# A change to a kernel

A Trainium2 kernel in raw Bass. Each change is traced through the code before it is run; then its result is given, and at the end why.

## The inputs

From the reference program:

~~~python
D_MODEL = 1024
BATCH = 1
SEQ = 256
DEPTH = 1
GRID_W = 64
CTX_LEN = 256
N_HEADS = 4
D_KEY = D_MODEL // 2
D_VAL = D_MODEL
HEAD_K = D_KEY // N_HEADS
HEAD_V = D_VAL // N_HEADS
DECAY_RANK = 16
DECAY_TAU = 16.0
CHUNK = 64
D_CONV = D_MODEL
CONV_W = 3
D_FF = ((-(-8 * D_MODEL // 3)) + 255) // 256 * 256
EPS = 1e-6
IN_SPLITS = (D_KEY, D_KEY, D_VAL, D_VAL, 2 * DECAY_RANK, D_CONV, D_CONV, D_CONV, D_MODEL, D_MODEL)
N_IN = sum(IN_SPLITS)
Q_BLOCK = 128
D_FF_2 = 2816
FFN_RES_WEIGHT = 0.5
ADA_SUBLAYERS = 3
ADA_WIDTH = ADA_SUBLAYERS * 3 * D_MODEL
MLA_HEADS = 8
MLA_Q_RANK = 256
MLA_KV_RANK = 128
MLA_NOPE = 64
MLA_ROPE = 32
MLA_V = 64
ROPE_THETA = 10000.0
CA_HEADS = 8
CA_HEAD_DIM = 64
CA_LEFT_CHUNKS = 8
CA_BAND = CA_LEFT_CHUNKS + 1
MAX_REL_DIST = 256
CA_WIDTH = CA_HEADS * CA_HEAD_DIM
MLA_OUT_WIDTH = MLA_HEADS * MLA_V
W_IN_COLS = MLA_Q_RANK + MLA_KV_RANK + MLA_ROPE + 3 * CA_WIDTH + 2 * D_MODEL
NEG_INF = -1e30
_drawn_inputs = setup_inputs
def setup_inputs(seed=0):
    out = dict(first_inputs(seed))
    for name, value in second_inputs(seed + 1).items():
        if name != "x":
            out[name + "_2"] = value
    return out
def setup_inputs(seed=0):
    import zlib
    import numpy as np
    out = dict(_drawn_inputs(seed))
    spreads = {}
    factors = {'ctx': 2.909,
     'c_ctx': 4.092,
     'b_ada': 4.261,
     'g_mix': 6.292,
     'w_dec_up': 3.168,
     'b_dec': 38.377,
     'g_head': 64.0,
     'g_ffn': 29.118,
     'g_final': 2.794,
     'mla_q_norm_2': 8.0,
     'mla_kv_norm_2': 3.252,
     'rel_bias_2': 4.617,
     'ffn2_norm_2': 3.999}
    for name, (base, spread) in spreads.items():
        noise = np.random.default_rng([zlib.crc32(name.encode()), seed]).standard_normal(out[name].shape)
        drawn = base * np.exp(spread * noise) if base else spread * noise
        out[name] = __import__('jax').numpy.asarray(drawn.astype(out[name].dtype))
    for name, factor in factors.items():
        out[name] = (out[name] * factor).astype(out[name].dtype)
    return out
~~~

## The kernel

This version passes the check below. Parts that the changes do not touch are left out, as marked.

~~~python
import math
from contextlib import ExitStack
import concourse.bass as bass
from concourse import mybir
F32 = mybir.dt.float32
F32R = mybir.dt.float32r
U32 = mybir.dt.uint32
I32 = mybir.dt.int32
ALU = mybir.AluOpType
ACT = mybir.ActivationFunctionType
AX = mybir.AxisListType
P = 128
D = 1024
T = 256
TT = T // P
KD = D // P
EPS = 1e-6
H1, HK, HV = 4, 128, 256
RANK = 16
CH = 64
NC = T // CH
DFF = 2816
NF = DFF // 256
H2 = 8
NOPE, ROPE, VD = 64, 32, 64
HR = ROPE // 2
QH = NOPE + ROPE
NEG = -1e30
QR, KVR = 256, 128
UC = 256
# ... lines 31 to 41 left out
N1, N2, NFF = len(P1), len(P2), 3 * NF
BASE_P1 = 0
BASE_FFN = [N1, N1 + NFF, N1 + 2 * NFF + N2]
# ... lines 45 to 47 left out
GLA_U0, GLA_U1 = P1.index(("cb", 0)), P1.index(("conv_out", 3))
TOKEN_MAJOR = ("v", "g", "mix_out", "ql", "kl", "cv", "out2")
def unit_banks(base, plan):
    banks, held, before = [], {}, []
# ... lines 52 to 54 left out
        elif kind in DUAL:
            b = [4, 5] if n % 2 == 0 else [6, 7]
        elif kind in ("uq", "ukv"):
            b = [0, 1, 2, 3]
        elif kind in ("bra", "brb"):
# ... lines 60 to 83 left out
for _kind in ("mla", "ca"):
    JOBS += [(_kind, 0, (0, 2, 4, 6)), (_kind, 0, (1, 3, 5, 7))]
# ... lines 86 to 107 stand in the diff
        def sb(name, shape, dt=F32):
            return ctx.enter_context(nc.sbuf_tensor(name, shape, dt))
        def sem(name):
            return ctx.enter_context(nc.semaphore(name))
        X = sb("X", [P, TT, D])
# ... lines 113 to 115 left out
        ada_raw = sb("ada_raw", [P, KD, UC])
# ... lines 117 to 145 left out
        c3 = cols(KD, 3)
        shift = cols(2, KD)
        scale = cols(2, KD)
        ss = cols(16)
        rstd = cols(16)
        oss = cols(8)
        orstd = cols(8)
# ... lines 153 to 157 left out
        acc = at(0, 20 * UC)
# ... lines 159 to 171 left out
        qT1 = at3(40, H1, T)
        kT1 = at3(44, H1, T)
        siga = at3(40, KD, T)
        kTc = at3(48, H1, T)
        Bc = at(52, 512)
        Dm = at(54, 512)
        q_in = at(56, 512)
        k_in = at(58, 512)
        k_out = at(60, 512)
        q_out = at(62, 512)
# ... lines 182 to 213 left out
        k_ctx = at(64, 512)
        cav = at3(68, TT, 512)
        U = at(72, 2048)
# ... lines 217 to 240 left out
        act_chain = sem("act_chain")
        dve_chain = sem("dve_chain")
# ... lines 243 to 248 stand in the diff
        vec_in = sem("vec_in")
        x_in = [sem("x_in0"), sem("x_in1")]
# ... lines 251 to 272 left out
        hlo_done = sem("hlo_done")
        zd_mm = sem("zd_mm")
        z_abs = sem("z_abs")
        z_log = sem("z_log")
        z_min = sem("z_min")
        la_done = sem("la_done")
        scan_done = sem("scan_done")
        ex_done = sem("ex_done")
        kc_done = sem("kc_done")
        dm_done = sem("dm_done")
        eq_done = sem("eq_done")
        qk_done = sem("qk_done")
# ... lines 285 to 292 left out
        osq_done = sem("osq_done")
        orstd_done = sem("orstd_done")
# ... lines 295 to 344 left out
        evac_sem = {"act": act_evac, "dve": dve_evac}
        def ring(u):
# ... lines 347 to 366 stand in the diff
            return w.rearrange("(k p) n -> p k n", p=P)[:, :, c0:c0 + n]
        def unit_source(kind, n):
            w1, w2 = a["w_in"][0], a["w_in_2"][0]
            first = {"dd": (w1, DD0), "k": (w1, K0), "v": (w1, V0), "q": (w1, Q0), "g": (w1, G0), "cb": (w1, CB0),
# ... lines 371 to 393 left out
        def _(sp):
            def load_unit(u, kind, n):
                src, k, w = unit_source(kind, n)
                if u >= RING:
                    sp.wait_ge(lo_ready, u - RING + 1)
                dst = raw[ring(u)][:, 0:k * w].rearrange("p (k w) -> p k w", k=k)
# ... lines 400 to 406 stand in the diff
                u0 = BASE_FFN[f]
                w_in = w_in.rearrange("(k p) n -> p k n", p=P)
                w_out = w_out.rearrange("(k p) n -> p k n", p=P)
                def load(u, i, src, k):
                    sp.wait_ge(lo_ready, lin(3, i, u - RING + 1))
# ... lines 412 to 417 left out
                def step(i, m):
                    load(u0 + 2, i, w_in[:, :, piece(UC, i, UC, UC)], KD)
                    load(u0 + 3, i, w_in[:, :, piece(UC, i, DFF + UC, UC)], KD)
                    load(u0 + 4, i, w_out[:, piece(2, i, 0, 2), :], 2)
                    if f < 2:
# ... lines 423 to 430 stand in the diff
                feed_forward_steps(sp, f, step)
                load(u0 + 3 * NF - 1, 0, w_out[:, 2 * (NF - 1):2 * NF, :], 2)
            for s, name in enumerate(("c", "c_ctx", "c_2")):
                src = a[name] if name == "c_ctx" else a[name].rearrange("o n -> (o n)")
                sp.dma_start(craw[:, s, :], src.rearrange("(p k) -> p k", k=KD)).then_inc(c_in, 16)
            for j in range(8):
                if j == 2:
                    for name, r0 in VEC.items():
                        v = a[name]
                        n = math.prod(v.shape) // P
                        src = bass.AP(tensor=v.tensor, offset=0, ap=[[P, n], [1, P]])
                        sp.dma_start(vrows[r0:r0 + n, :], src).then_inc(vec_in, 16)
                    for name, r0, n in (("b_ada", 0, 48), ("b_ada_2", 48, 72)):
                        src = bass.AP(tensor=a[name].tensor, offset=0, ap=[[P, n], [1, P]])
                        sp.dma_start(brows[r0:r0 + n, :], src).then_inc(vec_in, 16)
                sp.dma_start(ada0[j], a["w_ada"][0].rearrange("(p k) n -> p k n", k=KD)[:, :, UC * j:UC * j + UC])\
                    .then_inc(start_ada[j], 16)
                if j == 3:
                    sp.dma_start(ctxX, a["ctx"].rearrange(tok, p=P)).then_inc(x_in[0], 16)
# ... lines 450 to 460 stand in the diff
            if stop >= 2:
                load_ffn(0)
                sp.wait_ge(x_ready, 2)
                for q, name in enumerate(("g_final", "final_norm_2")):
                    if q == 0:
                        sp.dma_start(finrow[q], a[name].partition_broadcast(P)).then_inc(fin_in, 16)
                rb = a["rel_bias_2"]
                sp.dma_start(U, bass.AP(tensor=rb.tensor, offset=129 * H2, ap=[[H2, P], [1, T * H2]])).then_inc(u_in, 16)
                sp.dma_start(posi.bitcast(I32), a["positions_2"].rearrange("o (t p) -> p (o t)", p=P),
                             allow_slow_non_contiguous=True).then_inc(pos_in, 16)
            if stop >= 3:
                load_ffn(1)
# ... lines 473 to 483 stand in the diff
                sp.dma_start(finrow[1], a["final_norm_2"].partition_broadcast(P)).then_inc(fin_in, 16)
            if stop < 5:
# ... lines 486 to 488 left out
            for t in range(TT):
                if stop >= 5:
                    sp.wait_ge(out_done, t + 1)
                    sp.dma_start(yv[:, t, :], XN[:, t, :]).then_inc(stored, 16)
                else:
                    sp.wait_ge(x_ready, 2 * stop)
                    sp.dma_start(yv[:, t, :], X[:, t, :]).then_inc(stored, 16)
            sp.wait_ge(stored, 32)
# ... lines 497 to 510 left out
        def gla_pass(g):
            d, p = divmod(g, 2)
            return d, p, [c if d == 0 else NC - 1 - c for c in range(NC)]
        def pair3(v):
            return v.rearrange("p (h t) -> p h t", h=2)
        @block.gpsimd
        def _(pool):
            n_chain = [0]
            def link(ins):
                n_chain[0] += 1
                ins.then_inc(pool_chain, 1)
                pool.wait_ge(pool_chain, n_chain[0])
            def root(dst, src, width):
                link(nc.gpsimd.tensor_scalar(dst, src, 1.0 / width, EPS, ALU.mult, ALU.add))
                return nc.gpsimd.tensor_tensor(dst, dst, mhalf[:, 0:dst.shape[1]], ALU.pow)
# ... lines 526 to 529 left out
            def norm(n):
                for t in range(TT):
                    c = 2 * n + t
                    pool.wait_ge(sq_done, c + 1)
                    root(rstd[:, c:c + 1], ss[:, c:c + 1], D).then_inc(rstd_done, 1)
            def full_norm(q):
                for t in range(TT):
# ... lines 537 to 542 stand in the diff
                                    pattern=[[-1, P]], channel_multiplier=1).then_inc(ident_done, 1)
            norm(0)
# ... lines 545 to 554 left out
            link(nc.gpsimd.affine_select(out=causal[0][:, CH:P], in_=causal[0][:, CH:P], compare_op=ALU.is_ge,
                                         fill=0.0, base=-CH, pattern=[[0, CH]], channel_multiplier=1))
            link(nc.gpsimd.affine_select(out=causal[1][:, 0:CH], in_=causal[1][:, 0:CH], compare_op=ALU.is_ge,
                                         fill=0.0, base=CH - 1, pattern=[[0, CH]], channel_multiplier=-1))
# ... lines 559 to 578 stand in the diff
            pool.wait_ge(on_done, 8)
            gate_bias(0)
            for n in range(4):
                pool.wait_ge(act_evac, EV1[P1.index(("gb", n))][1])
                y = yT[:, 2 * n:2 * n + 2, :]
# ... lines 584 to 592 left out
                    ins = nc.gpsimd.memset(inv[:, f:f + 1], float(10000.0 ** (-2.0 * f / ROPE)))
                ins.then_inc(inv_done, 1)
# ... lines 595 to 603 stand in the diff
                full_norm(1)
        @block.scalar
        def _(act):
            n_chain = [0]
            def link(ins):
                n_chain[0] += 1
                ins.then_inc(act_chain, 1)
                act.wait_ge(act_chain, n_chain[0])
            def run(o, i, f=ACT.Copy, **kw):
                return nc.scalar.activation(o, i, f, **kw)
            def split(u, i=0):
# ... lines 615 to 617 left out
                if not isinstance(i, int) or u + 3 * i >= RING:
                    act.wait_ge(unit_used, lin(3, i, u - RING + 1))
                run(whi[ring(u)][:], raw[ring(u)][:]).then_inc(hi_ready, 1)
            def squares(n):
                for t in range(TT):
# ... lines 623 to 628 left out
                    src = (ctxX if n == 0 else X)[:, t, :]
                    run(junk, src, ACT.Square, accum_out=ss[:, 2 * n + t:2 * n + t + 1]).then_inc(sq_done, 1)
            def modulate(n):
# ... lines 632 to 634 left out
                for b in range(5):
                    g = 4 * n + b
                    if b < 4:
                        act.wait_ge(tr_done, g + 1)
                        for kk in range(2):
                            k = 2 * b + kk
                            ins = run(h[:, k, :], bank[norm_bank(n, b)][:, kk * T:kk * T + T], ACT.Identity,
                                      bias=shift[:, s, k:k + 1], scale=scale[:, s, k:k + 1])
# ... lines 643 to 646 left out
            def evac1(u):
                kind, n = P1[u]
                eng, count = EV1[u]
# ... lines 650 to 656 left out
                elif kind == "k":
                    run(kT1[:, two, :], b3[0])
                    run(kTc[:, two, :], b3[1]).then_inc(act_evac, 1)
                elif kind == "v":
                    run(v_l[:, :, UC * n:UC * n + UC], b3[0])
                    run(v_c[:, :, UC * n:UC * n + UC], b3[1]).then_inc(act_evac, 1)
                elif kind == "q":
                    run(qT1[:, two, :], b3[0], scale=float(HK) ** -0.5).then_inc(act_evac, 1)
# ... lines 665 to 686 left out
            def gla(slot):
# ... lines 688 to 690 left out
                d, p, order = gla_pass(g)
                if r == 0:
                    for s, E in ((0, k_ctx), (1, k_out)):
                        act.wait_ge(zd_mm, 2 * g + s + 1)
                        for h in range(2):
                            col = VEC["b_dec"] + H1 * d + 2 * p + h
# ... lines 697 to 724 stand in the diff
            def head_squares():
                act.wait_ge(o_mm, 1)
                for t in range(TT):
# ... lines 728 to 732 left out
                    ins.then_inc(osq_done, 1)
            def ffn(f):
                u0, n0 = BASE_FFN[f], NF * f
                def silu(i, u, b):
                    act.wait_ge(unit_used, lin(3, i, u + 1))
                    run(sF, bank[b][:], ACT.Silu).then_inc(silu_done, 1)
                def high(i, m):
                    act.wait_ge(prod_done, lin(1, i, n0 + 1))
                    run(hidden_part(B_hi, m), hF).then_inc(fhi_done, 1)
                def step(i, m):
                    silu(i, u0, 4) if m else silu(0, u0 + 1, 0)
                    split(u0 + 3, i)
                    high(i, m)
                    split(u0 + 4, i)
                    split(u0 + 5, i)
# ... lines 748 to 754 left out
            def second():
# ... lines 756 to 759 left out
                def evac2(n2):
# ... lines 761 to 776 left out
                    if kind == "cv":
                        run(cav[:, :, UC * n:UC * n + UC], b3).then_inc(act_evac, 1)
# ... lines 779 to 784 left out
                    if kind == "ukv":
                        for t in range(TT):
                            for x in range(2):
                                src = bank[2 * t + x][:].rearrange("p (h d) -> p h d", h=4)
                                run(kf[:, t, 4 * x:4 * x + 4, 0:NOPE], src[:, :, 0:NOPE])
                                dst = vm[:, t, 4 * x * VD:(4 * x + 4) * VD].rearrange("p (h d) -> p h d", h=4)
# ... lines 791 to 799 left out
                for n2 in range(N2):
# ... lines 801 to 813 left out
                    for half in range(2):
                        g = head_group(n2, half)
                        if g is not None:
                            act.wait_ge(qk_tr, g + 1)
                            dst = (qT2 if g < 4 else kT2)[0:QH, 2 * (g % 4):2 * (g % 4) + 2, :]
                            run(dst, bank[6 + g % 2][0:QH, :].rearrange("p (h t) -> p h t", h=2)).then_inc(qk_sb, 1)
                        slot = job_slot(n2, half)
                        if slot is not None and slot < NJ:
                            j = slot
                            kind, t, heads = JOBS[j]
                            K = P * (t + 1)
# ... lines 825 to 898 left out
        def _(pe):
# ... lines 900 to 923 left out
            def norm(n):
                src = norm_source(n)
                for t in range(TT):
                    pe.wait_ge(xn_done, 2 * n + t + 1)
                    for b in range(4):
# ... lines 929 to 934 left out
                        for kk in range(2):
                            k = 2 * b + kk
                            c = T * kk + P * t
                            ins = nc.tensor.transpose(bank[norm_bank(n, b)][:, c:c + P], src[:, t, P * k:P * k + P],
                                                      ident)
                        if t == TT - 1:
# ... lines 941 to 947 stand in the diff
                    ins = mm(bank[6 + x][:], ones[:], acc[:, c:c + 512], True, True)
                ins.then_inc(gr_mm, 1)
# ... lines 950 to 956 stand in the diff
                            ins = mm(bank[b][:, KD * x + k:KD * x + k + 1], acc[:, c:c + P], one, True, True)
                    ins.then_inc(as_mm, 1)
            def wait_banks(u, before, ev):
                for v in before:
                    eng, count = ev[v]
                    pe.wait_ge(evac_sem[eng], count)
            def gla(slot):
# ... lines 964 to 968 left out
                d, p, order = gla_pass(g)
# ... lines 970 to 981 left out
                if r == 3:
                    for s, src in ((0, pair3(k_ctx)), (1, pair3(k_out))):
# ... lines 984 to 990 stand in the diff
                                ins = nc.tensor.transpose(bank[6 + s][:, c:c + P], src[:, h, P * t:P * t + P], ident)
                        ins.then_inc(kt_tr, 1)
                if r == 4:
                    pe.wait_ge(kt_sb, 2 * g + 1)
                    for h in range(2):
                        c = HV * (2 * p + h)
                        for t in range(TT):
                            ins = mm(bank[6][:, HV * h:HV * h + HV], k_tokc[:, t, h, :], v_c[:, t, c:c + HV],
# ... lines 999 to 1004 stand in the diff
                                js = CH * c + CH // 2 * x
                                i0, ni = (CH * c, CH) if x == d else (js, CH // 2)
                                r0, c0 = js % P, P * (2 * (c // 2) + h) + i0 % P
                                ins = mm(bank[7][r0:r0 + CH // 2, c0:c0 + ni], k3[:, h, js:js + CH // 2],
# ... lines 1009 to 1019 left out
            def scan_step(g, n):
                d, p, order = gla_pass(g)
# ... lines 1022 to 1027 stand in the diff
                             S[n % 2][:, h, :], False, True, skip_group_check=True)
                if g == 3 and n == 3:
# ... lines 1030 to 1036 left out
            def ffn(f):
                u0, n0 = BASE_FFN[f], NF * f
                def up(u, i, b, parts=None):
                    pe.wait_ge(lo_ready, lin(3, i, u + 1))
# ... lines 1041 to 1044 left out
                def down(u, i, m, first, last):
                    pe.wait_ge(lo_ready, lin(3, i, u + 1))
                    pe.wait_ge(flo_done, lin(1, i, n0 + 1))
# ... lines 1048 to 1061 left out
                def step(i, m):
                    pe.wait_ge(prod_done, lin(1, i, n0 + 1))
                    up(u0 + 2, i, 4)
                    up(u0 + 3, i, 5)
                    down(u0 + 4, i, m, False, False)
# ... lines 1067 to 1070 left out
                pe.wait_ge(prod_done, n0 + 1)
# ... lines 1072 to 1075 left out
            def second():
                def job(slot):
                    if slot < NJ:
                        kind, t, heads = JOBS[slot]
                        K = P * (t + 1)
# ... lines 1081 to 1188 left out
            def after_half(n2, half, job, out_group):
                g = head_group(n2, half)
                if g is not None:
# ... lines 1192 to 1200 left out
                    src = qf if g < 4 else kf
# ... lines 1202 to 1236 left out
            for u, (kind, n) in enumerate(P1):
# ... lines 1238 to 1250 left out
                for half in range(2):
                    w0 = None
                    first = {"conv_out": (vlo_done, 0), "gla_out": (onlo_done, 0), "mix_out": (mglo_done, 0)}
# ... lines 1254 to 1286 left out
        def _(dve):
            n_chain = [0]
            def link(ins):
                n_chain[0] += 1
                ins.then_inc(dve_chain, 1)
                dve.wait_ge(dve_chain, n_chain[0])
            def tt(o, x, y, op):
                return nc.vector.tensor_tensor(o, x, y, op)
# ... lines 1295 to 1302 left out
            def split(u, i=0):
                if isinstance(i, int) and u + 3 * i >= LIMIT:
                    return
                dve.wait_ge(hi_ready, lin(3, i, u + 1))
                rest(wlo[ring(u)][:], raw[ring(u)][:], whi[ring(u)][:]).then_inc(lo_ready, 1)
            def adapt(n, i, dst, blk):
                s = 0 if blk == 0 else 2
# ... lines 1310 to 1316 stand in the diff
                    ins.then_inc(ada_mac, 1)
            def columns(n, b, gain, bias0, src):
                dve.wait_ge(as_mm, max(1, n))
                for s in src:
# ... lines 1321 to 1335 left out
            def norm(n):
                src, dst = (ctxX if n == 0 else X), norm_source(n)
                for t in range(TT):
                    c = 2 * n + t
                    dve.wait_ge(rstd_done, c + 1)
                    ts(dst[:, t, :], src[:, t, :], rstd[:, c:c + 1], None, ALU.mult).then_inc(xn_done, 1)
            def norm_low(n):
                h, (hi, lo) = norm_fp32(n), norm_dest(n)
                for b in range(4):
                    dve.wait_ge(hhi_done, 4 * n + b + 1)
                    k = slice(2 * b, 2 * b + 2)
                    rest(lo[:, k, :], h[:, k, :], hi[:, k, :]).then_inc(hlo_done, 1)
            def evac1(u):
# ... lines 1349 to 1352 left out
                if kind == "ch":
# ... lines 1354 to 1374 left out
                    tt(uS, cbS, yS, ALU.mult).then_inc(v_done, 1)
# ... lines 1376 to 1378 left out
                elif kind == "g":
# ... lines 1380 to 1387 left out
                    tt(o, o, T1.rearrange("p (t d) -> p t d", t=TT), ALU.mult).then_inc(gt_done, 1)
# ... lines 1389 to 1392 left out
                elif kind == "gla_out":
                    T = (T0, T1)[n % 2]
                    T3 = T.rearrange("p (m t) -> p m t", m=2)
                    dve.wait_ge(unit_used, u + 1)
                    tt(T3, b3, siga[:, two, :], ALU.mult).then_inc(dve_evac, 1)
                    dve.wait_ge(dve_evac, EV1[u][1])
                    dve.wait_ge(yb_done, n + 1)
                    tt(T3, T3, yT[:, two, :], ALU.add).then_inc(mg_done, 1)
# ... lines 1401 to 1404 left out
            def residual(u, n, b, count, old):
                T = (T0, T1)[n % 2].rearrange("p (t d) -> p t d", t=TT)
# ... lines 1407 to 1411 left out
                tt(T, bank[b][:].rearrange("p (t d) -> p t d", t=TT), g, ALU.mult).then_inc(dve_evac, 1)
# ... lines 1413 to 1417 left out
            def gla(slot):
                g, r = divmod(slot, 8)
                if g >= 4:
                    return
                d, p, order = gla_pass(g)
# ... lines 1423 to 1434 stand in the diff
                        if s == 0:
                            M3, R3 = pair3(M), pair3(Dm)
                            for h in range(2):
# ... lines 1438 to 1440 left out
                                else:
                                    ins = nc.vector.tensor_tensor_scan(R3[:, h, :], ones256, M3[:, h, :], 0.0,
                                                                       ALU.mult, ALU.add)
                        elif d == 0:
                            ins = nc.vector.tensor_tensor_scan(Bc, msk64, M, 0.0, ALU.mult, ALU.add)
# ... lines 1446 to 1461 stand in the diff
                    dve.wait_ge(sc_mm, g + 1)
                    m = causal[d].bitcast(U32).unsqueeze(1).to_broadcast([P, 4, P])
                    s4 = scT.rearrange("p a b c -> p (a b) c")
                    if p == 0:
                        link(nc.vector.memset(scT.rearrange("p a b c -> p (a b c)"), 0.0))
                    nc.vector.copy_predicated(s4, m, bank[7][:].rearrange("p (a c) -> p a c", a=4))\
                        .then_inc(sc_ready, 1)
# ... lines 1469 to 1474 stand in the diff
                        j = NC * h + c
                        ins = stt(S[(n + 1) % 2][:, h, :], S[n % 2][:, h, :], decay[:, j:j + 1],
                                  bank[6 + c % 2][:, HV * h:HV * h + HV], ALU.mult, ALU.add)
                    ins.then_inc(s_ready, 1)
            def norm_heads():
                dve.wait_ge(gh_in, 16)
                for t in range(TT):
                    dve.wait_ge(orstd_done, t + 1)
                    for h in range(H1):
                        stt(on[:, t, HV * h:HV * h + HV], bank[2 * t + h // 2][:, HV * (h % 2):HV * (h % 2) + HV],
                            orstd[:, 4 * t + h:4 * t + h + 1], ghb, ALU.mult, ALU.mult).then_inc(on_done, 1)
            def ffn(f):
                u0, n0 = BASE_FFN[f], NF * f
                def product(i, b):
                    dve.wait_ge(silu_done, lin(1, i, n0 + 1))
                    if i != 0 or n0:
                        dve.wait_ge(flo_done, lin(1, i, n0))
                    tt(hF, sF, bank[b][:], ALU.mult).then_inc(prod_done, 1)
                def low(i, m):
                    dve.wait_ge(fhi_done, lin(1, i, n0 + 1))
                    rest(hidden_part(B_lo, m), hF, hidden_part(B_hi, m)).then_inc(flo_done, 1)
                def step(i, m):
                    product(i, 5 if m else 1)
                    split(u0 + 3, i)
                    low(i, m)
                    split(u0 + 4, i)
                    if f < 2:
                        n1 = NADA1 + NADAF * f
                        if isinstance(i, int):
                            dst = acc[:, UC * (NADAF * f + i):UC * (NADAF * f + i) + UC]
# ... lines 1505 to 1510 stand in the diff
                feed_forward_steps(dve, f, step)
                product(NF - 1, 5)
                split(u0 + 3 * NF)
                low(NF - 1, NF - 1)
# ... lines 1515 to 1520 left out
                for t in range(TT):
                    if t == 0:
                        dve.wait_ge(half_down, f + 1)
                    else:
                        dve.wait_ge(unit_used, u0 + 3 * NF)
# ... lines 1526 to 1550 left out
            def second():
# ... lines 1552 to 1564 left out
                ts(nrd, nrd, -1.0, math.pi / 2, ALU.mult, ALU.add).then_inc(ang_done, 1)
                def evac2(n2):
# ... lines 1567 to 1580 left out
                    if kind == "brb":
# ... lines 1582 to 1587 left out
                        for x in range(2):
                            k = slice(4 * n + 2 * x, 4 * n + 2 * x + 2)
                            tt(siga2[:, k, :], siga2[:, k, :], sigb2[:, k, :], ALU.add).then_inc(mg_done, 1)
# ... lines 1591 to 1615 left out
                def job(j):
# ... lines 1617 to 1625 left out
                    else:
                        bias = U.rearrange("p (k h) -> p h k", h=H2)[:, heads[0]:heads[0] + 2 * nh - 1:2, 0:K][:, :, ::-1]
# ... lines 1628 to 1649 left out
                for n2 in range(N2):
# ... lines 1651 to 1677 left out
                        merge_low(1, 1)
                    if P2[n2] == ("out2", 0):
# ... lines 1680 to 1689 stand in the diff
            split(0)
            split(1)
# ... lines 1692 to 1695 left out
            for u in range(N1):
# ... lines 1697 to 1699 left out
                if GLA_U0 <= u <= GLA_U1:
                    gla(2 * (u - GLA_U0))
                    gla(2 * (u - GLA_U0) + 1)
                if u == GLA_U1 + 1:
                    norm_heads()
                if P1[u] == ("gla_out", 0):
# ... lines 1706 to 1714 stand in the diff
                norm_low(2)
                ffn(0)
# ... lines 1717 to 1730 left out
def turn_parts():
    left, parts = 2 * math.pi, []
    for _ in range(4):
        e = math.floor(math.log2(left))
        step = 2.0 ** (e - 7)
# ... lines 1736 to 1760 left out
~~~

## The check

Each version is built for the chip and then run in the instruction-level simulator with its race detector on. The run must end, and the outputs must be finite and agree with the reference within bounds. A version can fail by a data race, a semaphore race, a deadlock, NaN or inf, wrong values, a read of memory that it has not written, or a refusal by the build. The simulator fills memory that was never written with NaN and refuses most reads of bytes that still belong to an earlier tile.

## Change 1, to the kernel above

~~~diff
--- before.py
+++ after.py
@@ -86,22 +86,24 @@
     JOBS += [(_kind, 1, hs) for hs in ((0, 2), (1, 3), (4, 6), (5, 7))]
 NJ = len(JOBS)
 ADA = []
-for _blk, _col in ((0, 2), (0, 3), (0, 4), (1, 0), (1, 1),
-                   (0, 5), (1, 2), (1, 3), (1, 4), (1, 5),
-                   (1, 6), (1, 7), (1, 8)):
+for _blk, _col in ((0, 2), (0, 3), (0, 4), (0, 5),
+                   (1, 0), (1, 1), (1, 2), (1, 3), (1, 4),
+                   (1, 5), (1, 6), (1, 7),
+                   (1, 8)):
     ADA += [(_blk, _col * D + 256 * n) for n in range(4)]
-NADA1, NADAF = 20, 10
+NADA1, NADAF, NADA2 = 16, 10, 12
 ADA_P2 = NADA1 + 2 * NADAF
+ADA_LAST = ADA_P2 + NADA2
+LAST_STEPS = (0, NF - 4, NF - 3, NF - 2)
 def ada_pos(n):
-    return n if n < NADA1 else (n - NADA1) % 20
-GATE_UNITS = [0, 20, 24, 36, 48]
-NORM_UNITS = {2: (4, 8), 3: (12, 16), 4: (28, 32), 5: (40, 44)}
+    return n if n < NADA1 else n - NADA1 if n < ADA_P2 else n - ADA_P2
+GATE_UNITS = [0, 12, 24, 36, 48]
+NORM_UNITS = {2: (4, 8), 3: (16, 20), 4: (28, 32), 5: (40, 44)}
 VEC = {"g_mix": 0, "g_ffn": 8, "ffn1_norm_2": 16, "mix_norm_2": 24, "ffn2_norm_2": 32,
        "b_dec": 40, "w_conv": 48, "mla_q_norm_2": 72, "mla_kv_norm_2": 74}
 NVEC = 75
 BROWS = 48 + 72
-ADA1_STEP = {2 * n + 3: n for n in range(NADA1)}
-ADA2_STEP = {2 * n + 1: n for n in range(12)}
+ADA1_LOAD = [3, 5, 6, 8, 10, 12, 14, 16, 18, 20, 22, 24, 27, 30, 33, 36]
 def build(nc, a, out, stop=9):
     LIMIT = {1: N1 + 2, 2: N1 + NFF + 2, 3: BASE_P2 + 2, 4: BASE_P2 + N2 + 2}.get(stop, UNITS)
     with ExitStack() as ctx:
@@ -243,6 +245,7 @@
         pool_chain = sem("pool_chain")
         ada_landed = sem("ada_landed")
         ada_mac = sem("ada_mac")
+        ada_sum = sem("ada_sum")
         start_ada = [sem(f"start_ada{j}") for j in range(8)]
         c_in = sem("c_in")
         c_silu = sem("c_silu")
@@ -347,20 +350,21 @@
             return u % RING
         def landings(u, i=0):
             return lin(16, i, 16 * (u // RING + 1))
+        def ada_order(n):
+            return n if n < NADA1 else n - NADA1 if n < ADA_P2 else n - 2 * NADAF if n < ADA_LAST else n - NADA1 - NADA2
+        def ada_done(n):
+            if NADA1 <= n < ADA_P2 or n >= ADA_LAST:
+                return ada_mac, KD * (ada_order(n) + 1)
+            return ada_sum, ada_order(n) + 1
         def lin(a, i, b):
             if isinstance(i, tuple):
                 return i[0] * (3 * a) + (a * i[1] + b)
             return a * i + b
         def feed_forward_steps(eng, f, step):
-            first = 1
-            if f == 0:
-                for i in range(1, 4):
-                    step(i, i)
-                first = 4
             end = NF - 1 if f < 2 else NF - 4
-            with eng.Fori(0, (end - first) // 3) as j:
-                for m in range(3):
-                    step((j, first + m), first + m)
+            with eng.Fori(0, (end - 1) // 3) as j:
+                for m in range(1, 4):
+                    step((j, m), m)
             for i in range(end, NF - 1):
                 step(i, i)
         def cview(w, c0, n=UC):
@@ -400,7 +404,7 @@
                 sp.dma_start(dst, src).then_inc(landed[ring(u)], 16)
             def load_ada(n):
                 if n:
-                    sp.wait_ge(ada_mac, KD * n)
+                    sp.wait_ge(*ada_done(n - 1))
                 sp.dma_start(ada_raw[:], ada_source(n)).then_inc(ada_landed, 16)
             def load_ffn(f):
                 w_in, w_out = ffn_w[f]
@@ -423,8 +427,13 @@
                         n0 = NADA1 + NADAF * f
                         blk, c0 = ADA[n0 + m]
                         w = (a["w_ada"] if blk == 0 else a["w_ada_2"])[0].rearrange("(p k) n -> p k n", k=KD)
-                        sp.wait_ge(ada_mac, lin(KD, i, KD * n0))
+                        if n0 == NADA1 and m == 0:
+                            sp.wait_ge(*ada_done(n0 - 1))
+                        else:
+                            sp.wait_ge(ada_mac, lin(KD, i, KD * ada_order(n0)))
                         sp.dma_start(ada_raw[:], w[:, :, piece(UC, i, c0 - UC * m, UC)]).then_inc(ada_landed, 16)
+                    elif m in LAST_STEPS and i == m:
+                        load_ada(ADA_LAST + LAST_STEPS.index(m))
                 load(u0, 0, w_in[:, :, 0:UC], KD)
                 load(u0 + 1, 0, w_in[:, :, DFF:DFF + UC], KD)
                 step(0, 0)
@@ -450,11 +459,10 @@
                     sp.dma_start(X[:], a["x"].rearrange(tok, p=P)).then_inc(x_in[1], 16)
             for u, (kind, n) in enumerate(P1):
                 load_unit(u, kind, n)
-                if u == 3:
+                if u == ADA1_LOAD[0]:
                     sp.wait_ge(as_mm, 1)
-                    load_ada(0)
-                if u >= 8 and u % 2 == 0 and (u - 6) // 2 < NADA1:
-                    load_ada((u - 6) // 2)
+                if u in ADA1_LOAD:
+                    load_ada(ADA1_LOAD.index(u))
                 if (kind, n) == ("gla_out", 0):
                     sp.wait_ge(on_done, 8)
                     sp.dma_start(Xr, a["x"].rearrange(tok, p=P)).then_inc(xr_in, 16)
@@ -473,11 +481,8 @@
             if stop >= 4:
                 for n2, (kind, n) in enumerate(P2):
                     load_unit(BASE_P2 + n2, kind, n)
-                    if n2 == 0:
-                        load_ada(ADA_P2)
-                    if n2 >= 6 and n2 % 2 == 0 and (n2 - 4) // 2 < 11:
-                        load_ada(ADA_P2 + (n2 - 4) // 2)
-                load_ada(ADA_P2 + 11)
+                    if n2 % 2 == 0 and n2 // 2 < NADA2:
+                        load_ada(ADA_P2 + n2 // 2)
             if stop >= 5:
                 load_ffn(2)
                 sp.wait_ge(x_ready, 8)
@@ -537,6 +542,15 @@
                     c = 12 + 2 * q + t
                     pool.wait_ge(fsq_done, 2 * q + t + 1)
                     root(rstd[:, c:c + 1], ss[:, c:c + 1], D).then_inc(frs_done, 1)
+            def adapt(n):
+                s = 0 if ADA[n][0] == 0 else 2
+                dst = acc[:, UC * ada_pos(n):UC * ada_pos(n) + UC]
+                pool.wait_ge(ada_landed, 16 * (n + 1))
+                v = ada_raw
+                link(nc.gpsimd.tensor_tensor(v[:], v[:], c3[:, :, s:s + 1].to_broadcast([P, KD, UC]), ALU.mult))
+                link(nc.gpsimd.tensor_tensor(v[:, 0:4, :], v[:, 0:4, :], v[:, 4:8, :], ALU.add))
+                link(nc.gpsimd.tensor_tensor(v[:, 0:2, :], v[:, 0:2, :], v[:, 2:4, :], ALU.add))
+                nc.gpsimd.tensor_tensor(dst, v[:, 0, :], v[:, 1, :], ALU.add).then_inc(ada_sum, 1)
             nc.gpsimd.memset(mhalf, -0.5)
             link(nc.gpsimd.memset(ident, 0.0))
             nc.gpsimd.affine_select(out=ident, in_=ident, compare_op=ALU.not_equal, fill=1.0, base=0,
@@ -559,20 +573,19 @@
             nc.gpsimd.memset(msk64.rearrange("p (c j) -> p c j", j=CH)[:, :, 0:1], 0.0).then_inc(consts, 1)
             pool.dma_start(ghb, a["g_head"][0].partition_broadcast(P)).then_inc(gh_in, 16)
             pool.dma_start(wdec, a["w_dec_up"][0].rearrange("d r n -> r d n")).then_inc(dec_in, 16)
-            for g in range(4):
-                d, p, order = gla_pass(g)
-                kc3, EX = kTc[:, 2 * p:2 * p + 2, :], pair3(k_ctx)
-                pool.wait_ge(ex_done, g + 1)
-                lo, edge = (slice(0, T - 1), slice(T - 1, T)) if d == 0 else (slice(1, T), slice(0, 1))
-                nc.gpsimd.tensor_tensor(EX[:, :, lo], EX[:, :, lo], kc3[:, :, lo], ALU.mult)
-                nc.gpsimd.tensor_copy(EX[:, :, edge], kc3[:, :, edge]).then_inc(kc_done, 1)
-                pool.wait_ge(eq_done, 2 * g + 1)
-                for dst, src in ((q_in, qT1), (k_in, kT1), (q_out, qT1)):
-                    ins = nc.gpsimd.tensor_tensor(pair3(dst), pair3(dst), src[:, 2 * p:2 * p + 2, :], ALU.mult)
-                ins.then_inc(qk_done, 1)
-                pool.wait_ge(eq_done, 2 * g + 2)
-                nc.gpsimd.tensor_tensor(pair3(k_out), pair3(k_out), kT1[:, 2 * p:2 * p + 2, :], ALU.mult)\
-                    .then_inc(qk_done, 1)
+            pool.wait_ge(hlo_done, 8)
+            for u in range(N1):
+                if GLA_U0 <= u <= GLA_U1 and (u - GLA_U0) % 4 == 0:
+                    g = (u - GLA_U0) // 4
+                    p = g % 2
+                    for x, dsts in enumerate((((k_out, kT1),), ((k_in, kT1), (q_in, qT1)), ((q_out, qT1),))):
+                        pool.wait_ge(eq_done, 3 * g + x + 1)
+                        for dst, src in dsts:
+                            ins = nc.gpsimd.tensor_tensor(pair3(dst), pair3(dst), src[:, 2 * p:2 * p + 2, :], ALU.mult)
+                        ins.then_inc(qk_done, 1)
+                for n in range(NADA1):
+                    if ADA1_LOAD[n] == u + 1:
+                        adapt(n)
             for t in range(TT):
                 pool.wait_ge(osq_done, t + 1)
                 root(orstd[:, 4 * t:4 * t + 4], oss[:, 4 * t:4 * t + 4], HV).then_inc(orstd_done, 1)
@@ -595,9 +608,12 @@
             if stop >= 4:
                 norm(4)
                 gate_bias(3)
+                adapt(ADA_P2)
                 for j, w in ((0, QR), (1, KVR)):
                     pool.wait_ge(act_evac, EV2[j][1])
                     root(rs2[:, 2 * j:2 * j + 2], ss2[:, 2 * j:2 * j + 2], w).then_inc(lat_rs, 1)
+                for n in range(1, NADA2):
+                    adapt(ADA_P2 + n)
             if stop >= 5:
                 norm(5)
                 gate_bias(4)
@@ -697,28 +713,28 @@
                             ins = run(E[:, T * h:T * h + T], bank[6 + s][:, T * h:T * h + T], ACT.Abs,
                                       bias=vec[:, col:col + 1])
                         ins.then_inc(z_abs, 1)
-                        act.wait_ge(z_abs, 2 * g + s + 1)
-                        link(run(E, E, ACT.Exp, scale=-1.0))
-                        run(E, E, ACT.Ln, bias=1.0).then_inc(z_log, 1)
+                    act.wait_ge(z_abs, 2 * g + 2)
+                    run(k_ctx, k_ctx, ACT.Exp, scale=-1.0)
+                    link(run(k_out, k_out, ACT.Exp, scale=-1.0))
+                    run(k_ctx, k_ctx, ACT.Ln, bias=1.0).then_inc(z_log, 1)
+                    run(k_out, k_out, ACT.Ln, bias=1.0).then_inc(z_log, 1)
                 if r == 1:
                     act.wait_ge(scan_done, 2 * g + 1)
                     R, E = pair3(Dm), pair3(k_ctx)
                     lo, hi = slice(0, T - 1), slice(1, T)
                     run(E[:, :, lo] if d == 0 else E[:, :, hi], R[:, :, hi] if d == 0 else R[:, :, lo], ACT.Exp,
                         scale=1.0 / 16).then_inc(ex_done, 1)
-                    act.wait_ge(scan_done, 2 * g + 2)
+                    act.wait_ge(dm_done, 2 * g + 1)
+                    run(k_out, k_out, ACT.Exp, scale=1.0 / 16).then_inc(eq_done, 1)
+                    act.wait_ge(dm_done, 2 * g + 2)
+                    link(run(k_in, q_in, ACT.Exp, scale=-1.0 / 16))
+                    run(q_in, q_in, ACT.Exp, scale=1.0 / 16).then_inc(eq_done, 1)
                     last = CH - 1 if d == 0 else 0
                     B4 = Bc.rearrange("p (c j) -> p c j", j=CH)
                     run(decay.unsqueeze(2), B4[:, :, last:last + 1], ACT.Exp, scale=1.0 / 16)
-                    run(q_out, Bc, ACT.Exp, scale=1.0 / 16)
-                    act.wait_ge(dm_done, 2 * g + 1)
-                    run(q_in, Dm, ACT.Exp, scale=1.0 / 16)
-                    run(k_in, Dm, ACT.Exp, scale=-1.0 / 16).then_inc(eq_done, 1)
-                if r == 2:
-                    act.wait_ge(dm_done, 2 * g + 2)
-                    run(k_out, Dm, ACT.Exp, scale=1.0 / 16).then_inc(eq_done, 1)
+                    run(q_out, Bc, ACT.Exp, scale=1.0 / 16).then_inc(eq_done, 1)
                 if r == 3:
-                    act.wait_ge(eq_done, 2 * g + 2)
+                    act.wait_ge(ex_done, g + 1)
                     for s, dst in ((0, k_tokc), (1, k_tok)):
                         act.wait_ge(kt_tr, 2 * g + s + 1)
                         run(dst.rearrange("p a b c -> p (a b c)"), bank[6 + s][:]).then_inc(kt_sb, 1)
@@ -941,7 +957,7 @@
                             ins.then_inc(tr_done, 1)
             def gate_and_columns(r, n, b, free=None):
                 g0 = GATE_UNITS[r]
-                pe.wait_ge(ada_mac, KD * (g0 + 4))
+                pe.wait_ge(*ada_done(g0 + 3))
                 pe.wait_ge(gr_in, 16 * (r + 1))
                 for x in range(2):
                     c = UC * ada_pos(g0) + 512 * x
@@ -950,7 +966,7 @@
                 if n is not None:
                     if free:
                         pe.wait_ge(*free)
-                    pe.wait_ge(ada_mac, KD * (NORM_UNITS[n][1] + 4))
+                    pe.wait_ge(*ada_done(NORM_UNITS[n][1] + 3))
                     for x in range(2):
                         for k in range(KD):
                             c = UC * ada_pos(NORM_UNITS[n][x]) + P * k
@@ -984,7 +1000,7 @@
                         if s == 0:
                             pe.wait_ge(kc_done, g + 1)
                         else:
-                            pe.wait_ge(qk_done, 2 * g + 2)
+                            pe.wait_ge(qk_done, 3 * g + 1)
                         for t in range(TT):
                             for h in range(2):
                                 c = P * (2 * t + h)
@@ -999,6 +1015,7 @@
                                      t == 0, t == TT - 1)
                     ins.then_inc(s0_mm, 1)
                     pe.wait_ge(kt_sb, 2 * g + 2)
+                    pe.wait_ge(qk_done, 3 * g + 2)
                     for h in range(2):
                         for c in range(NC):
                             for x in range(2):
@@ -1022,6 +1039,8 @@
                 c = order[n]
                 t, off = c // 2, CH * (c % 2)
                 rows = slice(off, off + CH)
+                if n == 0:
+                    pe.wait_ge(qk_done, 3 * g + 3)
                 pe.wait_ge(s_ready, 4 * g + n + 1)
                 for h in range(2):
                     ins = mm(bank[2 * t + p][rows, HV * h:HV * h + HV], pair3(q_out)[:, h, CH * c:CH * c + CH],
@@ -1310,7 +1329,7 @@
                 dve.wait_ge(ada_landed, lin(16, i, 16 * (n + 1)))
                 for k in range(KD):
                     if k:
-                        dve.wait_ge(ada_mac, lin(KD, i, KD * n + k))
+                        dve.wait_ge(ada_mac, lin(KD, i, KD * ada_order(n) + k))
                         ins = stt(dst, ada_raw[:, k, :], c3[:, k, s:s + 1], dst, ALU.mult, ALU.add)
                     else:
                         ins = ts(dst, ada_raw[:, k, :], c3[:, k, s:s + 1], None, ALU.mult)
@@ -1423,12 +1442,13 @@
                 if slot == 0:
                     dve.wait_ge(consts, 1)
                 if r == 0:
-                    for s, M, E in ((0, k_in, k_ctx), (1, q_out, k_out)):
+                    for s, M in ((0, k_in), (1, q_out)):
                         dve.wait_ge(z_abs, 2 * g + s + 1)
                         for h in range(2):
                             col = VEC["b_dec"] + H1 * d + 2 * p + h
                             ts(M[:, T * h:T * h + T], bank[6 + s][:, T * h:T * h + T], vec[:, col:col + 1], 0.0,
                                ALU.add, ALU.min).then_inc(z_min, 1)
+                    for s, M, E in ((0, k_in, k_ctx), (1, q_out, k_out)):
                         dve.wait_ge(z_min, 4 * g + 2 * s + 2)
                         dve.wait_ge(z_log, 2 * g + s + 1)
                         link(tt(M, M, E, ALU.subtract))
@@ -1446,16 +1466,17 @@
                         else:
                             ins = nc.vector.tensor_tensor_scan(Bc[:, ::-1], msk64, M[:, ::-1], 0.0, ALU.mult, ALU.add)
                         ins.then_inc(scan_done, 1)
-                if r in (1, 2):
-                    B3, D3 = (v.rearrange("p (c j) -> p c j", j=CH) for v in (Bc, Dm))
+                    B3, K3, D3 = (v.rearrange("p (c j) -> p c j", j=CH) for v in (Bc, k_out, q_in))
                     mid, last = (CH // 2 - 1, CH - 1) if d == 0 else (CH // 2, 0)
+                    dve.wait_ge(scan_done, 2 * g + 2)
+                    tt(K3, B3[:, :, last:last + 1].to_broadcast([P, 8, CH]), B3, ALU.subtract).then_inc(dm_done, 1)
+                    tt(D3, B3, B3[:, :, mid:mid + 1].to_broadcast([P, 8, CH]), ALU.subtract).then_inc(dm_done, 1)
                 if r == 1:
-                    dve.wait_ge(scan_done, 2 * g + 2)
                     dve.wait_ge(ex_done, g + 1)
-                    tt(D3, B3, B3[:, :, mid:mid + 1].to_broadcast([P, 8, CH]), ALU.subtract).then_inc(dm_done, 1)
-                if r == 2:
-                    dve.wait_ge(eq_done, 2 * g + 1)
-                    tt(D3, B3[:, :, last:last + 1].to_broadcast([P, 8, CH]), B3, ALU.subtract).then_inc(dm_done, 1)
+                    kc3, EX = kTc[:, 2 * p:2 * p + 2, :], pair3(k_ctx)
+                    lo, edge = (slice(0, T - 1), slice(T - 1, T)) if d == 0 else (slice(1, T), slice(0, 1))
+                    tt(EX[:, :, lo], EX[:, :, lo], kc3[:, :, lo], ALU.mult)
+                    nc.vector.tensor_copy(EX[:, :, edge], kc3[:, :, edge]).then_inc(kc_done, 1)
                 if r == 4:
                     dve.wait_ge(s0_mm, g + 1)
                     nc.vector.tensor_copy(S[0].rearrange("p h d -> p (h d)"), bank[6][:]).then_inc(s_ready, 1)
@@ -1469,6 +1490,8 @@
                 if r >= 5:
                     n = r - 5
                     c = order[n]
+                    if n == 0:
+                        dve.wait_ge(eq_done, 3 * g + 3)
                     dve.wait_ge(kv_mm, 3 * g + n + 1)
                     dve.wait_ge(s_ready, 4 * g + n + 1)
                     for h in range(2):
@@ -1505,6 +1528,9 @@
                         else:
                             dst = acc[:, bass.ds(lin(UC, i, UC * NADAF * f), UC)]
                         adapt(n1, i, dst, ADA[n1 + m][0])
+                    elif m in LAST_STEPS and i == m:
+                        n1 = ADA_LAST + LAST_STEPS.index(m)
+                        adapt(n1, 0, acc[:, UC * ada_pos(n1):UC * ada_pos(n1) + UC], ADA[n1][0])
                     split(u0 + 5, i)
                 split(u0 + 2)
                 step(0, 0)
@@ -1680,10 +1706,6 @@
                         gate_row(3)
                         columns(5, 0, VEC["ffn2_norm_2"], bias_col(5), (0,))
                         dve.wait_ge(gr_done, 4)
-                    if n2 in ADA2_STEP:
-                        n = ADA_P2 + ADA2_STEP[n2]
-                        p = UC * ada_pos(n)
-                        adapt(n, 0, acc[:, p:p + UC], ADA[n][0])
                 evac2(N2 - 1)
             norm(0)
             norm(1)
@@ -1706,9 +1728,6 @@
                     gate_row(0)
                     columns(2, 3, VEC["g_ffn"], bias_col(2), (0,))
                     dve.wait_ge(gr_done, 1)
-                if u in ADA1_STEP:
-                    n = ADA1_STEP[u]
-                    adapt(n, 0, acc[:, UC * n:UC * n + UC], ADA[n][0])
             evac1(N1 - 1)
             if stop >= 2:
                 norm(2)
~~~

### Trace

1. The hunks, in order.
 - Tables: ADA is reordered; NADA1=16, NADA2=12; the acc slots, gate units and norm units are renumbered; `ADA1_LOAD` is new.
 - Semaphore `ada_sum`, helpers `ada_order` and `ada_done`, and `feed_forward_steps` without its special case for f=0.
 - SP: new waits and places for the loads into `ada_raw`.
 - Pool: a new `adapt`, and a GLA loop merged with the adapts.
 - ACT: Exp/Ln regrouped, `eq_done` three per pass.
 - PE: `qk_done` 3g+1, 3g+2, 3g+3, and waits through `ada_done`.
 - DVE: differences go straight into k_out and q_in, the kTc product moves here, and the P1 and P2 adapts are removed while LAST_STEPS adapts are added.

2. Tables. ADA holds 13·4=52 units. Units 0-3 are gate 0; 4-11 norm 2; 12-15 gate 1; 16-23 norm 3; 24-27 gate 2; 28-35 norm 4; 36-39 gate 3; 40-47 norm 5; 48-51 gate 4. GATE_UNITS and NORM_UNITS agree. All FFN units from 16 to 35 are now block 1 with contiguous columns, so the unrolled trips for f=0 are no longer needed. f<2 gives trips 1..9 (three iterations of three). f=2 gives 1..6, then 7, 8, 9, which matches `LAST_STEPS` (0,7,8,9).

3. Counts. `ada_mac`: FFN orders are 0..19, hence 160 increments; unit 48 has order 48-16-12=20 and waits 160+k. `ada_sum`: P1 gives 16, and unit 47 gives 47-20+1=28. SP before unit 16 waits `ada_sum` 16; before unit 26 `ada_mac` 80; before unit 48 `ada_sum` 28; before unit 49 `ada_mac` 168. `ada_landed` stays 16(n+1), with loads in order 0..51. These agree.

4. Does a new acc slot overwrite one still to be read? FFN0 writes 0..9 while gate 1 sits in 12..15. Norm 2 and gate 0 (0..11) are consumed first through `gr_done` and `as_mm`. FFN1 writes 10..19 after gate 1 was used for FFN0's residual. P2 writes 0..11 after Pool's `norm(4)`, whose input X follows gate 2. LAST uses 12..15. No clash in the printed lines.

5. Pool's adapt operands are SBUF fp32, legal for GPSIMD. Each halving is linked through `pool_chain`, and the final add increments `ada_sum`. The SP load waits on that sum, so `ada_raw` is not overwritten early. c3 is finished before `as_mm` 1, which gates the first load.

6. GLA in pass g. ACT waits `z_abs` 2g+2, writes Exp into k_ctx and k_out, links, then takes Ln of both. The Trainium skill states that ScalarE's queue is strict FIFO, so the link on the second Exp covers the first. DVE consumes each at `z_log` 2g+1 and 2g+2, scans into Dm and Bc, then writes k_out (`dm_done` 2g+1) and q_in (2g+2). ACT exponentiates k_out (`eq_done` 3g+1); k_in then q_in, with a link between (3g+2); decay and q_out (3g+3). Pool increments `qk_done` three times in the same order. PE transposes after 3g+1, scores after 3g+2, and reads q_out at n==0 after 3g+3. For g=3 the ends are 12 and 12.

7. Reuse in the next pass. Is Bc rewritten while ACT reads it? DVE waited `eq_done` 3g+3 at r=5. Is q_in rewritten under the scores? DVE waited `sc_mm` g+1. Banks 6 and 7 for the transposes: `kc_done` and `qk_done` both follow DVE's `z_min` reads. decay is read only after 3g+3. These close.

8. DVE's kTc product waits `ex_done`; the edge column is disjoint from what ACT wrote, and the earlier Ln is covered by `z_log`. kTc's evacuation precedes on ACT.

9. P2 queueing. Unit 38 loads after unit n2=4 and waits for Pool's adapt(37), which follows the latent roots of P2 units 0 and 1. Those need only earlier loaded units plus the lookahead. The removed `ADA2_STEP` reached 23, so n2=22 exists and all twelve are loaded.

10. P1 queueing during the passes. SP at unit ADA1_LOAD[n] waits for adapt(n-1), which Pool does at u=ADA1_LOAD[n-1]-1. A pass before it needs units up to u, with lookahead u+2 ≤ ADA1_LOAD[n]. That part cannot cycle.

11. What about the tail of Pool's loop? `for u in range(N1)` finishes every adapt, including n=15 with load position 36, before `pool.wait_ge(osq_done, t + 1)` and the `root(orstd...)` that raises `orstd_done`. DVE at `u == GLA_U1 + 1` calls `norm_heads`, which waits `orstd_done`. Before the change the roots followed the four passes directly. So the question is whether SP can load unit 36 while DVE stands in `norm_heads`.

12. RING. A loop trip i advances three units, while `ring(u)` ignores i and `landings` adds 16 per i; that is consistent only with RING=3. SP before unit 36 therefore waits `lo_ready` 36-3+1=34, meaning DVE has done split(33). The prologue `split(0)`, `split(1)` and `LIMIT` N1+2 indicate a lookahead of two, so at loop u DVE has split at most u+2.

13. Position of GLA_U1+1. P1's list is left out. The widths give dd 1, k 2, v 4, q 2, then cb, the second conv input, ch and conv_out at 4 each. With four g or four gb units before the end of the span as well, `norm_heads` stands at about 29; with neither, 25. siga lies at 40..48 over qT1 and kT1, so the units that write it must follow the passes. The g evacuation ends `tt(o, o, T1...)` with `gt_done`, which reads like scaling the normalised heads and would put g later still.

14. Running u=29: splits reach 31 at most, so `lo_ready` is ≤32 and SP can load through unit 34. Unit 36 needs 34. adapt(15) waits `ada_landed` 256, which never arrives; Pool never raises `orstd_done`; DVE never makes split(33). At u=25 the block is already at unit 33. Only with both g and gb before the span ends (u=33, `lo_ready` up to 36) would it drain.

15. Weighing. Counts, acc slots and the GLA hand-offs close. The Pool queue places the head roots behind adapts that depend on later units, and DVE must pass the head norm to let those units load. This would stop every schedule, and precedes any output. The remaining doubt is the unprinted P1 order. The forecast is a deadlock.

Verdict before the run: it deadlocks (chance of passing: 36 in 100).

### Result

The version deadlocked.

~~~text
DeadlockException: Deadlock detected!
simulate(): machine quiescent with 62 timeline(s) still parked — deadlock:
  core 0 I-1389: parked on SemWait { wait: SyncWait { sync_type: semaphore, id: 107, ant_name: Some("dve_evac"), wait_mode: sem_ge_imm, wait_value: Some(5), wait_reg: None }, receive_overhead_ns: 8 }
  core 0 I-164: parked on SemWait { wait: SyncWait { sync_type: semaphore, id: 104, ant_name: Some("lo_ready"), wait_mode: sem_ge_imm, wait_value: Some(29), wait_reg: None }, receive_overhead_ns: 0 }
  core 0 I-4304: parked on SemWait { wait: SyncWait { sync_type: semaphore, id: 107, ant_name: Some("dve_evac"), wait_mode: sem_ge_imm, wait_value: Some(5), wait_reg: None }, receive_overhead_ns: 29 }
~~~

## Trying a fix

Steps 11 and 12 found it. DVE likely waits in `norm_heads` at unit 25, having made 28 of the 29 `lo_ready` counts; the fifth `dve_evac` likely belongs to `g` afterwards. Pool then needs `ada_landed` 240, from unit 33's position, before it raises `orstd_done`.

~~~diff
--- before.py
+++ after.py
@@ -584,10 +584,11 @@
                             ins = nc.gpsimd.tensor_tensor(pair3(dst), pair3(dst), src[:, 2 * p:2 * p + 2, :], ALU.mult)
                         ins.then_inc(qk_done, 1)
+                if u == GLA_U1 + 1:
+                    for t in range(TT):
+                        pool.wait_ge(osq_done, t + 1)
+                        root(orstd[:, 4 * t:4 * t + 4], oss[:, 4 * t:4 * t + 4], HV).then_inc(orstd_done, 1)
                 for n in range(NADA1):
                     if ADA1_LOAD[n] == u + 1:
                         adapt(n)
-            for t in range(TT):
-                pool.wait_ge(osq_done, t + 1)
-                root(orstd[:, 4 * t:4 * t + 4], oss[:, 4 * t:4 * t + 4], HV).then_inc(orstd_done, 1)
             pool.wait_ge(on_done, 8)
             gate_bias(0)
~~~

At `GLA_U1 + 1`, likely 25, Pool makes the roots after the adapts with positions up to 24. SP can still load through unit 30, so the head squares do not depend on a held adapt. DVE then frees units 31 and up. All counts and `pool_chain` links stay balanced. The risk is a later fault, in P2 or in a reused `acc` slot, which the deadlock hid; the printed counts show none. Chance of passing: 82 in 100.

The patched version passed the check.

The three waits printed in the message name neither `orstd_done` nor `ada_landed`, so the ring is read from the code. The patch moves only the roots, and its pass confirms that their place in Pool's queue was the fault, and that the check meets no second fault behind it; the patched version was not run on a chip. The patch cures the fault. The P1 and P2 adapts stay on Pool, but those of P1 after unit 25 now stand in its queue behind the head roots, so they can no longer run while Pool would otherwise wait for the head squares. The unit 25 rests on the left-out P1 order.

## Why change 1 failed

The rule is this: each engine passes its waits in their written order, so a signal written after a wait cannot come before that wait ends. Here the waits on Pool, SP and DVE close a ring. With `norm_heads` at unit 25, DVE waits for Pool's roots before it makes split(28), SP waits for split(28) before it loads unit 31, and Pool waits in adapt(14) for the load that SP issues after unit 33.

Before the change DVE did the adapts itself, inside its own unit loop, and Pool's roots directly followed the four passes. No root then stood behind a load that a later split had to release.

A chip would hang too: the Trainium skill's page on debugging hangs names unsatisfiable semaphore waits as a cause.

The trace in hindsight. The forecast was right. Step 11 decided it, naming the roots behind every adapt; steps 12 and 14 gave the arithmetic. Step 13 rested on the left-out P1 order and left 25 or about 29 open. The wait on 29 fits 25: at 29, with splits to 31, `lo_ready` would already be 32. Step 14 worked mainly through 29 and adapt(15); its short remark covers 25, the case that fits. The 36 percent chance of passing reflected mainly that unprinted order. The pass of the patched version bears out that the counts and hand-offs which the trace closed do hold in the check.

To carry over. When work moves to another engine's queue, list what that queue emitted after the new block, and check whether the block's own inputs need loads that wait on those later signals.
